# A change to a kernel

A Trainium2 kernel in Tile for eight cores. Each change is traced through the code before it is run; then its result is given, and at the end why.

## The inputs

From the reference program:

~~~python
D_MODEL = 1024
BATCH = 1
SEQ = 256
DEPTH = 2
N_MIXERS = 2
N_ATTN_LAYERS = (DEPTH + 1) // 2
N_RET_LAYERS = DEPTH // 2
NORM_EPS = 1e-6
N_NORMS = 6
D_FF = 2816
DILATED_GROUPS = ((128, 1), (512, 4), (2048, 16))
N_GROUPS = len(DILATED_GROUPS)
H_A = 16
DH_A = 64
D_A = H_A * DH_A
ATTN_IN_COLS = N_GROUPS * 3 * D_A
BLK = 64
NEG_INF = -1e30
NUM_BUCKETS = 32
REL_MAX_DISTANCE = 1024
H_R = 4
DK_R = D_MODEL // H_R
DV_R = 2 * D_MODEL // H_R
D_V = H_R * DV_R
RET_IN_COLS = 2 * H_R * DK_R + 3 * D_V
RET_CHUNK = 128
ROPE_BASE = 10000.0
kernel_name = "hybrid_dilated_attn_retention_macaron"
_drawn_inputs = setup_float32
def setup_float32(seed: int = 0) -> dict:
    key = jax.random.key(0)
    ks = jax.random.split(key, 12)
    f32 = jnp.float32
    x = jax.random.normal(ks[0], (BATCH, SEQ, D_MODEL), f32)
    norm_gains = 1.0 + 0.05 * jax.random.normal(ks[1], (DEPTH, N_NORMS, D_MODEL), f32)
    ffn_w_gate = jax.random.normal(ks[2], (DEPTH, 2, D_MODEL, D_FF), f32) * D_MODEL ** -0.5
    ffn_w_up = jax.random.normal(ks[3], (DEPTH, 2, D_MODEL, D_FF), f32) * D_MODEL ** -0.5
    ffn_w_down = jax.random.normal(ks[4], (DEPTH, 2, D_FF, D_MODEL), f32) * D_FF ** -0.5
    attn_w_in = jax.random.normal(ks[5], (N_ATTN_LAYERS, D_MODEL, ATTN_IN_COLS), f32) * D_MODEL ** -0.5
    attn_w_out = jax.random.normal(ks[6], (N_ATTN_LAYERS, D_A, D_MODEL), f32) * D_A ** -0.5
    rel_bias = 0.5 * jax.random.normal(ks[7], (N_GROUPS * H_A, NUM_BUCKETS), f32)
    ret_w_in = jax.random.normal(ks[8], (N_RET_LAYERS, D_MODEL, RET_IN_COLS), f32) * D_MODEL ** -0.5
    ret_w_out = jax.random.normal(ks[9], (N_RET_LAYERS, D_V, D_MODEL), f32) * D_V ** -0.5
    base = -(5.0 + jnp.arange(H_R, dtype=f32)) * math.log(2.0)
    ret_decay_logit = base[None, None, :] + 0.1 * jax.random.normal(ks[10], (N_RET_LAYERS, 2, H_R), f32)
    return {"x": x, "norm_gains": norm_gains, "ffn_w_gate": ffn_w_gate, "ffn_w_up": ffn_w_up,
            "ffn_w_down": ffn_w_down, "attn_w_in": attn_w_in, "attn_w_out": attn_w_out,
            "rel_bias": rel_bias, "ret_w_in": ret_w_in, "ret_w_out": ret_w_out,
            "ret_decay_logit": ret_decay_logit}
def setup_float32(seed=0):
    import zlib
    import numpy as np
    out = dict(_drawn_inputs(seed))
    spreads = {}
    factors = {}
    for name, (base, spread) in spreads.items():
        noise = np.random.default_rng([zlib.crc32(name.encode()), seed]).standard_normal(out[name].shape)
        drawn = base * np.exp(spread * noise) if base else spread * noise
        out[name] = __import__('jax').numpy.asarray(drawn.astype(out[name].dtype))
    for name, factor in factors.items():
        out[name] = (out[name] * factor).astype(out[name].dtype)
    return out
def setup_inputs():
    return {k: jnp.asarray(v).astype(jnp.bfloat16) for k, v in setup_float32(0).items()}
~~~

## The kernel

This version passes the check below.

~~~python
import math
import numpy as np
import concourse.bass as bass
import concourse.tile as tile
from concourse import mybir
G8 = [list(range(8))]
BF = mybir.dt.bfloat16
F32 = mybir.dt.float32
I32 = mybir.dt.int32
A = mybir.AluOpType
AF = mybir.ActivationFunctionType
AX = mybir.AxisListType
EPS = 1e-6
MAGIC = 1597463007.0
_C = (1.87625699, -1.25139632, 0.375139998)
CR = _C[2]
K0, K1 = _C[0] / CR, _C[1] / CR
D = 1024
FF = 352
CH = ((0, 128), (128, 128), (256, 96))
def input_shard_spec():
    c8 = ("core_a", "core_b", "hbm")
    return {
        "ffn_w_gate": (None, None, None, c8),
        "ffn_w_up": (None, None, None, c8),
        "ffn_w_down": (None, None, c8, None),
        "attn_w_out": (None, c8, None),
        "ret_w_out": (None, ("core_a", "core_b"), None),
        "ret_decay_logit": (None, None, ("core_a", "core_b")),
    }
def _bf16(a):
    import ml_dtypes
    return np.ascontiguousarray(np.asarray(a, dtype=np.float32).astype(ml_dtypes.bfloat16))
def _buckets(rel):
    half, max_exact = 16, 8
    n = np.abs(rel)
    large = max_exact + (np.log(np.maximum(n, 1) / max_exact) / np.log(1024 / max_exact) * (half - max_exact)).astype(
        np.int64
    )
    large = np.minimum(large, half - 1)
    return (rel > 0) * half + np.where(n < max_exact, n, large)
def _bias_table():
    variants = [(0, -1), (0, 0), (0, 1), (1, 0), (2, 0)]
    out = np.zeros((33, 5, 256), np.float32)
    dil = (1, 4, 16)
    for v, (g, sh) in enumerate(variants):
        for m in range(256):
            delta = 2 * (m - 127) + sh
            ok = delta % dil[g] == 0 and abs(delta) <= 64 * dil[g] and m < 255
            if ok:
                out[int(_buckets(np.array([delta]))[0]), v, m] = 1.0
            else:
                out[32, v, m] = -1e30
    return out
def _rope_tables():
    inv = 1.0 / (10000.0 ** np.linspace(0.0, 1.0, 128))
    inv = inv.astype(np.float32)
    out = np.zeros((2, 128, 2, 128), np.float32)
    for t in range(2):
        pos = (2 * np.arange(128) + t).astype(np.float32)
        ang = (inv[:, None] * pos[None, :]).astype(np.float32)
        out[t, :, 0] = np.cos(ang.astype(np.float64))
        out[t, :, 1] = np.sin(ang.astype(np.float64))
    return out
def _decay_tables():
    out = np.zeros((2, 128, 4, 2, 128), np.float32)
    j = np.arange(128)[:, None]
    i = np.arange(128)[None, :]
    for t in range(2):
        for s in range(2):
            diff = 2 * (i - j) + t - s
            out[t, :, 0, s] = np.maximum(diff, 0)
            out[t, :, 1, s] = (diff >= 0) / 16.0
            out[t, :, 2, s] = np.maximum(-diff, 0)
            out[t, :, 3, s] = (diff <= 0) / 16.0
    return out
def kernel(tc: tile.TileContext, ins: dict, outs: list) -> None:
    nc = tc.nc
    consts = dict(
        bias=nc.inline_tensor(_bf16(_bias_table().reshape(33, 1280)), name="bias_onehot"),
        rope=nc.inline_tensor(np.ascontiguousarray(_rope_tables().reshape(256, 256)), name="rope_tab"),
        decay=nc.inline_tensor(_bf16(_decay_tables().reshape(256, 1024)), name="decay_tab"),
        ident=nc.inline_tensor(
            _bf16(np.concatenate([np.eye(128), np.eye(128)[::-1]], axis=1)), name="ident_tab"
        ),
    )
    with (
        tc.sbuf_pool(name="wts", bufs=1) as wp,
        tc.sbuf_pool(name="wk", bufs=2) as wk,
        tc.psum_pool(name="ps", bufs=1) as ps,
        tc.tile_pool(name="dr", bufs=1, space=bass.MemoryType.DRAM) as dr,
        tc.manual_schedule(
            engines={
                mybir.EngineType.PE, mybir.EngineType.DVE, mybir.EngineType.Activation, mybir.EngineType.SP
            }
        ),
    ):
        _body(tc, ins, outs, consts, wp, wk, ps, dr)
def _body(tc, ins, outs, consts, wp, wk, ps, dr):
    nc = tc.nc
    PE, V, S, Gp, SY = nc.tensor, nc.vector, nc.scalar, nc.gpsimd, nc.sync
    pid = SY.partition_id()
    own_t = SY.snap(pid % 2)
    head = SY.snap(pid // 2)
    flight = []
    def ld(out, in_, depth=3):
        d = SY.dma_start(out=out, in_=in_)
        if len(flight) >= depth:
            tc.add_manual_dep(
                d.ins,
                flight[-depth],
                mybir.DependencyInfo(mybir.DependencyClass.Sync, mybir.DependencyReason.DATA),
                reason="loads in flight",
            )
        flight.append(d.ins.name)
    xin = wp.tile([128, 2, D], BF, name="xin")
    xsrc = ins["x"][0].rearrange("(i t) d -> i t d", t=2)
    ld(xin[:, 0], xsrc[:, 0], 9)
    idt = wp.tile([128, 256], BF, name="idt")
    ld(idt[:], consts["ident"][:, :], 9)
    ident, flip = idt[:, 0:128], idt[:, 128:256]
    dl = wp.tile([1, 2], BF, name="dl")
    ld(dl[:], ins["ret_decay_logit"][0].rearrange("a b -> b a"), 9)
    ld(xin[:, 1], xsrc[:, 1], 9)
    graw = wp.tile([128, 12, 8], BF, name="graw")
    gsrc = ins["norm_gains"].rearrange("l n (p k) -> p (l n) k", k=8)
    with nc.allow_non_contiguous_dma(reason="small gain table"):
        ld(graw[:, 0:1], gsrc[:, 0:1], 9)
    wg, wu, wd = {}, {}, {}
    queue = []
    def ldq(out, in_):
        queue.append((out, in_))
    def pump(n, after=None):
        for _ in range(min(n, len(queue))):
            out, in_ = queue.pop(0)
            d = SY.dma_start(out=out, in_=in_)
            if after is not None:
                tc.add_manual_dep(
                    d.ins,
                    after.ins.name,
                    mybir.DependencyInfo(mybir.DependencyClass.Sync, mybir.DependencyReason.DATA),
                    reason="loads follow an exchange",
                )
    def load_ffn(l, f, ld, extra=None):
        slot = l * 2 + f if l * f == 0 else 0
        g_ = wp.tile([128, 8, FF], BF, name=f"wg{l}{f}", tag=f"wg{slot}")
        u_ = wp.tile([128, 8, FF], BF, name=f"wu{l}{f}", tag=f"wu{slot}")
        d_ = wp.tile([128, 3, D], BF, name=f"wd{l}{f}", tag=f"wd{slot}")
        for dst, src in ((g_, ins["ffn_w_gate"]), (u_, ins["ffn_w_up"])):
            sv = src[l, f].rearrange("(p k) f -> p k f", k=8)
            for k in range(0, 8, 4):
                ld(dst[:, k : k + 4], sv[:, k : k + 4])
        if extra is not None:
            extra()
        ds_ = ins["ffn_w_down"][l, f]
        for c, (c0, n) in enumerate(CH):
            ld(d_[:n, c], ds_[c0 : c0 + n])
        wg[l, f], wu[l, f], wd[l, f] = g_, u_, d_
    xown = wp.tile([32, D], BF, name="xown")
    oh = wp.tile([33, 1280], BF, name="oh")
    rb = wp.tile([33, 3, 2], BF, name="rb")
    V.memset(rb[32:33], 1.0)
    def load_small():
        ld(xown[:], ins["x"][0, bass.ds(pid * 32, 32), :], 9)
        ld(oh[:], consts["bias"][:, :], 9)
        with nc.allow_non_contiguous_dma(reason="small tables"):
            for g in range(3):
                ld(rb[0:32, g], ins["rel_bias"][bass.ds(pid * 2 + 16 * g, 2), :].rearrange("r b -> b r"), 9)
            ld(graw[:, 1:12], gsrc[:, 1:12], 9)
    load_ffn(0, 0, lambda o, i: ld(o, i, 9), load_small)
    wqkv = wp.tile([128, 9, 8, 128], BF, name="wqkv")
    qsrc = ins["attn_w_in"][0].rearrange("(p k) (c f) -> p c k f", k=8, f=1024)
    for n, c in enumerate((1, 0, 4, 3, 7, 6, 2, 5, 8)):
        (ldq if n >= 5 else ld)(wqkv[:, c], qsrc[:, c, :, bass.ds(pid * 128, 128)])
    bias = wp.tile([128, 2, 6, 128], BF, name="bias")
    scr = dr.tile([10, 256], BF, name="scr")
    tbs = wp.tile([2, 5, 256], BF, name="tbs")
    wao = wp.tile([128, D], BF, name="wao")
    def queue_bias():
        for h in range(2):
            ldq(bias[:, h, 0:5], bass.AP(scr[:].tensor, scr[:].offset + h * 1280, [[1, 128], [256, 5], [1, 128]]))
    def queue_rest():
        ldq(wao[:], ins["attn_w_out"][0])
        load_ffn(0, 1, ldq)
        ldq(dtab[:], consts["decay"][bass.ds(own_t * 128, 128), :].rearrange("p (c s n) -> p c s n", c=4, s=2))
        load_ffn(1, 0, ldq)
        ldq(rtab[:], consts["rope"][:, :].rearrange("(t p) (c n) -> p t c n", t=2, c=2))
        ldq(rtq[:], consts["rope"][bass.ds(own_t * 128, 128), :].rearrange("p (c n) -> p c n", c=2))
        rsrc = ins["ret_w_in"][0].rearrange("(p k) f -> p k f", k=8)
        for t_, base, n in ((wrk, 1024, 256), (wrv, 2048, 512), (wrq, 0, 256), (wrf, 4096, 512), (wrb, 6144, 512)):
            step = 1024 // n
            for k in range(0, 8, step):
                ldq(t_[:, k : k + step], rsrc[:, k : k + step, bass.ds(head * n + base, n)])
        for c in range(4):
            ldq(wro[:, c], ins["ret_w_out"][0, c * 128 : c * 128 + 128])
        load_ffn(1, 1, ldq)
    rtab = wp.tile([128, 2, 2, 128], F32, name="rtab")
    rtq = wp.tile([128, 2, 128], F32, name="rtq")
    dtab = wp.tile([128, 4, 2, 128], BF, name="dtab")
    wrq = wp.tile([128, 8, 256], BF, name="wrq")
    wrk = wp.tile([128, 8, 256], BF, name="wrk")
    wrr = wp.tile([128, 3, 8, 512], BF, name="wrr")
    wrv, wrf, wrb = (wrr[:, i] for i in range(3))
    wro = wp.tile([128, 4, D], BF, name="wro")
    ones = wp.tile([128, 128], BF, name="ones")
    V.memset(ones[:], 1.0 / D)
    one = wp.tile([128, 128], BF, name="one")
    V.memset(one[:], 1.0)
    onesf = wp.tile([128, 128], F32, name="onesf")
    V.memset(onesf[:], 1.0)
    onef = onesf[0:1, 0:1]
    epsr = wp.tile([1, 128], F32, name="epsr")
    V.memset(epsr[:], EPS)
    onerow = onesf[0:1, 0:16]
    def warm(n):
        pw = ps.tile([128, 4, 128], F32, name="pw", tag="gu", bufs=3)
        for i in range(n):
            PE.matmul(
                pw[:], ones[:], ones[:].unsqueeze(1).to_broadcast([128, 4, 128]), start=(i == 0), stop=(i == n - 1)
            )
    def table(func, after):
        d = S.preload_act_table(func)
        if after is not None:
            tc.add_manual_dep(
                d.ins,
                after.ins.name,
                mybir.DependencyInfo(mybir.DependencyClass.NoSync, mybir.DependencyReason.DATA),
                reason="table order",
            )
    def newton(m, n, fill=()):
        fill = list(fill)
        def tmp(nm):
            return wk.tile([128, n], F32, name=nm, tag=f"{nm}_{n}")
        def gap():
            if fill:
                fill.pop(0)()
        y, a, z, p1, r = (tmp(x) for x in ("nw_y", "nw_a", "nw_z", "nw_p", "nw_r"))
        V.tensor_scalar(
            out=y[:].bitcast(I32), in0=m.bitcast(I32), scalar1=-0.5, scalar2=MAGIC, op0=A.mult, op1=A.add
        )
        V.tensor_tensor(out=a[:], in0=y[:], in1=y[:], op=A.mult)
        gap()
        V.tensor_tensor(out=z[:], in0=a[:], in1=m, op=A.mult)
        gap()
        V.scalar_tensor_tensor(out=p1[:], in0=z[:], scalar=K1, in1=z[:], op0=A.add, op1=A.mult)
        gap()
        V.scalar_tensor_tensor(out=r[:], in0=p1[:], scalar=K0, in1=y[:], op0=A.add, op1=A.mult)
        return r
    table(AF.Exp, None)
    warm(5)
    pdl = ps.tile([128, 2], F32, name="pdl", tag="st", bufs=2)
    PE.matmul(pdl[:], one[0:1, :], dl[:], start=True, stop=True)
    edl = wp.tile([128, 2], F32, name="edl")
    d = S.activation(out=edl[:], in_=pdl[:], func=AF.Exp)
    table(AF.Ln, d)
    lg = wp.tile([128, 2], F32, name="lg")
    d = S.activation(out=lg[:], in_=edl[:], func=AF.Ln, scale=-1.0, bias=1.0)
    gain = wp.tile([128, 12, 8], F32, name="gain")
    V.tensor_copy(gain[:, 0], graw[:, 0])
    def gb(l, n):
        return gain[:, l * 6 + n].unsqueeze(2)
    def gb2(l, n):
        return gain2[:, l * 6 + n].unsqueeze(2)
    def new_hm():
        return wk.tile([128, 2, 8, 128], BF, name="hm")
    def kj(hm, t, k):
        return hm[:, t].rearrange("p r (k j) -> p r k j", k=8)[:, :, k, :]
    def jk(hm, t, k):
        return hm[:, t].rearrange("p r (j k) -> p (r j) k", k=8)[:, :, k]
    hm0 = wk.tile([128, 8, 2, 128], BF, name="hm")
    for t in range(2):
        src = xin[:, t].rearrange("i (p k) -> i k p", k=8)
        for hf in range(2):
            tag, bufs = (("dn", 2), ("dn", 2), ("sm", 1), ("st", 2))[t * 2 + hf]
            pt = ps.tile([128, 4, 128], BF, name="pt", tag=tag, bufs=bufs)
            for k in range(4):
                PE.transpose(pt[:, k], src[:, hf * 4 + k], ident)
            if hf == 0:
                V.tensor_tensor(
                    out=hm0[:, 0:4, t], in0=pt[:], in1=gain[:, 0, 0:4].unsqueeze(2).to_broadcast([128, 4, 128]),
                    op=A.mult,
                )
            else:
                for k in range(4):
                    d = S.activation(
                        out=hm0[:, 4 + k, t], in_=pt[:, k], func=AF.Copy, scale=gain[:, 0, 4 + k : 5 + k]
                    )
        if t == 0:
            warm(2)
    ssq = wp.tile([128, 2], F32, name="ssq")
    xsq, xsq2 = (wrr[:, i, 0:2].rearrange("p a b -> p (a b)") for i in range(2))
    d = S.activation(out=xsq, in_=xin[:, 0], func=AF.Square, accum_out=ssq[:, 0:1])
    table(AF.Silu, d)
    V.scalar_tensor_tensor(
        out=xsq2, in0=xin[:, 1], scalar=1.0, in1=xin[:, 1], op0=A.mult, op1=A.mult, accum_out=ssq[:, 1:2]
    )
    ms0 = wp.tile([128, 2], F32, name="ms0")
    V.tensor_scalar(out=ms0[:], in0=ssq[:], scalar1=1.0 / D, scalar2=EPS, op0=A.mult, op1=A.add)
    r0 = newton(ms0[:], 2)
    r0d = wk.tile([128, 2, 128], F32, name="r0d", tag="f256", bufs=5)
    for t in range(2):
        V.tensor_scalar(out=r0d[:, t], in0=ident, scalar1=r0[:, t : t + 1], scalar2=None, op0=A.mult)
    for i, f in ((1, 0.5 * CR), (2, 1.0), (3, CR), (4, 1.0), (5, 0.5 * CR), (6, 1.0), (7, 0.5 * CR), (8, 1.0),
                 (9, CR), (10, 1.0), (11, 0.5 * CR)):
        Gp.tensor_scalar(out=gain[:, i], in0=graw[:, i], scalar1=f, scalar2=None, op0=A.mult)
    gain2 = wp.tile([128, 11, 8], F32, name="gain2")
    Gp.tensor_tensor(out=gain2[:], in0=gain[:, 0:11], in1=gain[:, 1:12], op=A.mult)
    def exchange(dst, src, stream, **how):
        with tc.collective(replica_groups=G8, shared_outs=[dst], sems=1, stream=stream) as cc:
            (sem,) = cc.sems
            inc = cc.remote_dma_broadcast_einops(dst, src, remote_sem=sem, **how)
            cc.wait_inc(sem, inc, acquire=[dst])
    def a2a(part, t):
        recv = wk.tile([128, 8, 128], BF, name=f"recv{t}", bufs=1)
        exchange(recv[:], part[:].rearrange("p s k j -> p s (k j)"), f"s{t}", rearrange="R p S f -> S p R f")
        return recv
    def ag(dst, src, stream):
        exchange(dst, src, stream, repeat="R p f -> S p R f")
    def evict_bank(pds, part, q, fn):
        o = part[:, :, q * 4 : q * 4 + 4, :].rearrange("p s k j -> p k s j")
        return fn(o, pds[q][:].rearrange("p k (s j) -> p k s j", s=8))
    def evict_part(pds, part):
        ev = []
        for q in range(2):
            o = part[:, :, q * 4 : q * 4 + 4, :].rearrange("p s k j -> p k s j")
            i = pds[q][:].rearrange("p k (s j) -> p k s j", s=8)
            ev.append(V.tensor_copy(o, i) if q == 0 else S.activation(out=o, in_=i, func=AF.Copy))
        return ev
    def new_pds():
        return [ps.tile([128, 4, 128], F32, name=f"pd{q}", tag="dn", bufs=2) for q in range(2)]
    xT = [None, None]
    def own_rows():
        pto = ps.tile([128, 8, 32], BF, name="pto", tag="st", bufs=2)
        osrc = xown[:].rearrange("r (p k) -> r k p", k=8)
        for k in range(8):
            PE.transpose(pto[:, k], osrc[:, k], ident[0:32, 0:32])
        for t in range(2):
            x_ = wk.tile([128, 8, 16], F32, name=f"xT{t}")
            V.tensor_copy(x_[:], pto[:].rearrange("p k (j t) -> p t k j", t=2)[:, t])
            xT[t] = x_
    B3 = [128, 8, 16]
    def mean_sq(src, t, eps):
        st = ps.tile([128, 16], F32, name="st", tag="st", bufs=2)
        PE.matmul(st[:], epsr[:], eps, start=True, stop=False)
        sq = wk.tile(B3, BF, name=f"sq{t}")
        S.activation(out=sq[:], in_=src, func=AF.Square)
        def mm():
            for k in range(8):
                PE.matmul(st[:], ones[:], sq[:, k], start=False, stop=(k == 7))
            return st
        return mm
    def residual_gain(t, pre):
        xg = wk.tile(B3, F32, name=f"xg{t}", bufs=1)
        Gp.tensor_tensor(out=xg[:], in0=xT[t][:], in1=gb(*pre).to_broadcast(B3), op=A.mult)
        return xg
    def chain(t, recv, slots, post, pre, m_prev, nxt, mixer=False, loads=0):
        hm, s, ms = nxt
        if pre is not None:
            xg = residual_gain(t, pre)
        sm = ps.tile(B3, F32, name="sm", tag="sm", bufs=1)
        for n, r in enumerate(slots):
            PE.matmul(
                sm[:], ident, recv[:, r].rearrange("p (k j) -> p k j", k=8),
                start=(n == 0), stop=(n == len(slots) - 1),
            )
        mm = mean_sq(sm[:], t, onerow if m_prev is None else m_prev[0:1, :])
        if pre is not None:
            hgg = wk.tile(B3, F32, name=f"hgg{t}", bufs=1)
            V.tensor_tensor(out=hgg[:], in0=sm[:], in1=gb2(*post).to_broadcast(B3), op=A.mult)
        hg = wk.tile(B3, F32, name=f"hg{t}", bufs=1)
        V.tensor_tensor(out=hg[:], in0=sm[:], in1=gb(*post).to_broadcast(B3), op=A.mult)
        fill = list((yield) or ())
        def gap():
            if fill:
                fill.pop(0)()
        st = mm()
        rs = newton(st[:], 16, fill[:3])
        fill = fill[3:]
        gap()
        rb_ = rs[:].unsqueeze(1).to_broadcast(B3)
        hr = wk.tile(B3, F32, name=f"hr{t}", bufs=1)
        x_ = wk.tile(B3, F32 if pre is not None else BF, name=f"xT{t}" if pre is not None else f"xo{t}")
        if pre is not None:
            hr2 = wk.tile(B3, F32, name=f"hr2{t}", bufs=1)
            V.tensor_tensor(out=hr2[:], in0=hgg[:], in1=rb_, op=A.mult)
            Gp.tensor_tensor(out=hr[:], in0=hg[:], in1=rb_, op=A.mult)
            gap()
            snd = wk.tile([128, 128], BF, name=f"snd{t}")
            so = snd[:].rearrange("p (j k) -> p k j", k=8) if mixer else snd[:].rearrange("p (k j) -> p k j", k=8)
            d = V.tensor_tensor(out=so, in0=hr2[:], in1=xg[:], op=A.add)
            ag(hm[:, t], snd[:], f"s{t}")
            pump(loads, d)
        while fill:
            gap()
        yield
        if pre is not None:
            Gp.tensor_tensor(out=x_[:], in0=hr[:], in1=xT[t][:], op=A.add)
        else:
            V.tensor_tensor(out=hr[:], in0=hg[:], in1=rb_, op=A.mult)
            V.tensor_tensor(out=x_[:], in0=hr[:], in1=xT[t][:], op=A.add)
        xT[t] = x_
        if pre is not None:
            mm2 = mean_sq(x_[:], t, onerow)
        yield
        if pre is not None:
            st2 = mm2()
        fill = yield
        if pre is not None:
            r2 = newton(st2[:], 16, fill or ())
            ag(s[:, t], r2[:], f"q{t}")
            S.copy(ms[t][:], st2[0:1, :])
        yield
    def run(gen):
        for _ in gen:
            pass
    def out_rows(t):
        row = wk.tile([16, 128, 8], BF, name="row")
        for hf in range(2):
            pr = ps.tile([16, 4, 128], BF, name="pr", tag="gu", bufs=3)
            for k in range(4):
                PE.transpose(pr[:, k], xT[t][:, hf * 4 + k], ident)
            o = row[:, :, hf * 4 : hf * 4 + 4].rearrange("r p k -> r k p")
            if hf == 0:
                V.tensor_copy(o, pr[:])
            else:
                S.activation(out=o, in_=pr[:], func=AF.Copy)
        big = (wqkv, wrr)[t][0:16].rearrange("p a b c -> p (a b c)")[:, 0 : 8 * D]
        every = big.rearrange("p (r d) -> p r d", r=8)
        ag(every, row[:].rearrange("r p k -> r (p k)"), f"s{t}")
        SY.dma_start(out=outs[0][0].rearrange("(r j t) d -> t j r d", r=8, t=2)[t], in_=every)
    def new_stage():
        return (
            new_hm(),
            wk.tile([128, 2, 8, 16], F32, name="sall"),
            [wk.tile([1, 16], F32, name=f"ms{t}") for t in range(2)],
        )
    def gate_up(l, f, t, stage):
        hm, s, _ = stage
        h = wk.tile([128, 3, 128], BF, name=f"h{t}")
        sb = s[:, t].rearrange("p r j -> p (r j)")
        pgs, sls = {}, {}
        def mm(c, which):
            c0, n = CH[c]
            if which == 0:
                pgs[c] = ps.tile([128, 2, 128], F32, name="pg", tag="gu", bufs=3)
            w_ = (wg, wu)[which][l, f]
            for k in range(8):
                PE.matmul(pgs[c][:n, which], w_[:, k, c0 : c0 + n], kj(hm, t, k), start=(k == 0), stop=(k == 7))
        def gs(c):
            n = CH[c][1]
            gs_ = wk.tile([128, 128], F32, name="gs", tag="gs", bufs=3)
            V.tensor_tensor(out=gs_[:n], in0=pgs[c][:n, 0], in1=sb[:n], op=A.mult)
            sls[c] = wk.tile([128, 128], BF, name="sl", tag="sl", bufs=3)
            S.activation(out=sls[c][:n], in_=gs_[:n], func=AF.Silu, scale=CR)
        def hh(c):
            n = CH[c][1]
            V.tensor_tensor(out=h[:n, c], in0=pgs[c][:n, 1], in1=sls[c][:n], op=A.mult)
        return mm, gs, hh, h
    def down_mm(pds, l, f, h, c):
        c0, n = CH[c]
        wv = wd[l, f][:n, c].rearrange("q (p k) -> q k p", k=8)
        for kk in range(8):
            PE.matmul(
                pds[kk // 4][:, kk % 4], wv[:, kk], h[:n, c],
                start=(c == 0 and kk % 4 == 0), stop=(c == 2 and kk % 4 == 3),
            )
    def down_out(pds, t, loads):
        part = wk.tile([128, 8, 8, 16], BF, name=f"part{t}", bufs=1)
        ev = evict_part(pds, part)
        recv = a2a(part, t)
        pump(loads, ev[-1])
        return recv
    def down(l, f, t, h, loads=0):
        pds = new_pds()
        for c in range(3):
            down_mm(pds, l, f, h, c)
        return down_out(pds, t, loads)
    def half(l, f, t, stage, other, loads):
        mm, gs, hh, h = gate_up(l, f, t, stage)
        order = [(c, w_) for c in range(3) for w_ in range(2)]
        for u in order[:3]:
            mm(*u)
        next(other)
        mm(*order[3])
        def last():
            mm(*order[4])
            mm(*order[5])
            gs(2)
        other.send([lambda: gs(0), lambda: gs(1), lambda: hh(0), last, lambda: hh(1), lambda: hh(2)])
        pds = new_pds()
        down_mm(pds, l, f, h, 0)
        next(other)
        down_mm(pds, l, f, h, 1)
        next(other)
        down_mm(pds, l, f, h, 2)
        part = wk.tile([128, 8, 8, 16], BF, name=f"part{t}", bufs=1)
        evict_bank(pds, part, 0, S.copy)
        ev = evict_bank(pds, part, 1, S.copy)
        recv = a2a(part, t)
        pump(loads, ev)
        next(other)
        return recv
    def ffn(l, f, stage, p1, post, pre, mixer=False, loads=0, out_rows=None):
        nxt = new_stage() if pre is not None else (None, None, None)
        rc0 = half(l, f, 0, stage, p1, loads)
        n0 = chain(0, rc0, range(8), post, pre, stage[2][0], nxt, mixer, loads)
        rc1 = half(l, f, 1, stage, n0, loads)
        if out_rows is not None:
            out_rows(0)
        n1 = chain(1, rc1, range(8), post, pre, stage[2][1], nxt, mixer, loads)
        return nxt, n1
    stage0 = new_stage()
    stage = new_stage()
    s0 = stage0[1][:].rearrange("p t r j -> p (t r j)")
    pgs = [ps.tile([128, 2, 256], F32, name="pg0", tag="gu", bufs=3) for _ in CH]
    for k in range(8):
        for c, (c0, n) in enumerate(CH):
            PE.matmul(
                pgs[c][:n, 0], wg[0, 0][:, k, c0 : c0 + n], hm0[:, k].rearrange("p t n -> p (t n)"),
                start=(k == 0), stop=(k == 7),
            )
    prs = ps.tile([128, 256], F32, name="prs", tag="st", bufs=2)
    hh = wk.tile([128, 3, 2, 128], BF, name="hh", bufs=1)
    pus = []
    for c, (c0, n) in enumerate(CH):
        pu = ps.tile([128, 256], F32, name="pu", tag=("dn", "dn", "sm")[c], bufs=(2, 2, 1)[c])
        for k in range(8):
            PE.matmul(
                pu[:n], wu[0, 0][:, k, c0 : c0 + n], hm0[:, k].rearrange("p t n -> p (t n)"),
                start=(k == 0), stop=(k == 7),
            )
        pus.append(pu)
        if c == 0:
            PE.matmul(prs[:], onesf[:], r0d[:].rearrange("p t n -> p (t n)"), start=True, stop=True)
            V.tensor_copy(s0, prs[:])
    sl0 = []
    for c, (c0, n) in enumerate(CH):
        gs = wk.tile([128, 256], F32, name="gs0", tag="f256", bufs=5)
        V.tensor_tensor(out=gs[:n], in0=pgs[c][:n, 0], in1=s0[:n], op=A.mult)
        sl = wk.tile([128, 256], BF, name="sl0", bufs=3)
        dsl = S.activation(out=sl[:n], in_=gs[:n], func=AF.Silu, scale=CR)
        sl0.append(sl)
    for c, (c0, n) in enumerate(CH):
        V.tensor_tensor(out=hh[:n, c].rearrange("p t n -> p (t n)"), in0=pus[c][:n], in1=sl0[c][:n], op=A.mult)
    own_rows()
    for g, v0, nv in ((0, 0, 2), (0, 2, 1), (1, 3, 1), (2, 4, 1)):
        pb = ps.tile([2, 512], F32, name="pb", tag="gu", bufs=3)
        PE.matmul(pb[:, : nv * 256], rb[:, g], oh[:, v0 * 256 : (v0 + nv) * 256], start=True, stop=True)
        S.activation(
            out=tbs[:, v0 : v0 + nv], in_=pb[:, : nv * 256].rearrange("p (v m) -> p v m", v=nv), func=AF.Copy
        )
    table(AF.Exp, dsl)
    mms = [mean_sq(xT[t][:], t, onerow) for t in range(2)]
    SY.dma_start(out=scr[:].rearrange("(h v) m -> h v m", h=2), in_=tbs[:])
    queue_bias()
    queue_rest()
    rc0 = down(0, 0, 0, hh[:, :, 0], 1)
    for t in range(2):
        st2 = mms[t]()
        S.copy(stage0[2][t][:], st2[0:1, :])
    n0 = chain(0, rc0, range(8), (0, 1), (0, 2), stage0[2][0], stage, True, 1)
    rc1 = down(0, 0, 1, hh[:, :, 1], 1)
    p1 = chain(1, rc1, range(8), (0, 1), (0, 2), stage0[2][1], stage, True, 1)
    next(n0)
    run(n0)
    hm, s, ms = stage
    qT = wp.tile([128, 3, 2, 128], BF, name="qT")
    kT = wp.tile([128, 3, 2, 128], BF, name="kT")
    vv = wp.tile([128, 2, 384], BF, name="vv")
    def s_column(row):
        pc = ps.tile([128, 1], F32, name="pc", tag="st", bufs=2)
        PE.matmul(pc[:], row, onef, start=True, stop=True)
        sc_ = wk.tile([128, 1], F32, name="scol", bufs=4)
        V.tensor_scalar(out=sc_[:], in0=pc[:], scalar1=CR, scalar2=None, op0=A.mult)
        return sc_
    def qk(t, g, tag, bufs):
        st_ = s[:, t].rearrange("p r j -> p (r j)")
        pq = ps.tile([128, 2, 128], F32, name="pq", tag=tag, bufs=bufs)
        for w_ in (1, 0):
            for k in range(8):
                PE.matmul(pq[:, w_], wqkv[:, g * 3 + w_, k], jk(hm, t, k), start=(k == 0), stop=(k == 7))
        def ev(w_):
            V.scalar_tensor_tensor(
                out=(kT if w_ else qT)[:, g, t], in0=pq[:, w_], scalar=CR if w_ else 0.125 * CR, in1=st_,
                op0=A.mult, op1=A.mult,
            )
        return [lambda: ev(1), lambda: ev(0)]
    def values(t):
        pv = ps.tile([128, 3, 128], F32, name="pv", tag="dn", bufs=2)
        for g in range(3):
            for k in range(8):
                PE.matmul(
                    pv[:, g], jk(hm, t, k), wqkv[:, g * 3 + 2, k], start=(g == 0 and k == 0), stop=(g == 2 and k == 7)
                )
        scol = s_column(s[0:1, t].rearrange("p r j -> p (r j)"))
        return S.activation(out=vv[:, t], in_=pv[:].rearrange("p g f -> p (g f)"), func=AF.Copy, scale=scol[:])
    diags, pTs, pds_ = {}, {}, {}
    def bias_of(t, h, c):
        return bias[:, h, (1, 2, 3, 4)[c] if t == 0 else (0, 1, 3, 4)[c]]
    KT = ((0, 0), (0, 1), (1, None), (2, None))
    def scores(t, h):
        hs_ = slice(h * 64, h * 64 + 64)
        sc = ps.tile([128, 4, 128], F32, name="sc", tag="gu", bufs=3)
        if t == 0:
            PE.matmul(sc[:], flip, bias[:, h, 1:5], start=True, stop=False)
        else:
            bv = bias[:, h].rearrange("p (a b) n -> p a (b n)", a=2)[:, :, 0:256]
            PE.matmul(sc[:].rearrange("p (a b) n -> p a (b n)", a=2), flip, bv, start=True, stop=False)
        PE.matmul(sc[:, 0:2], qT[hs_, 0, t], kT[hs_, 0], start=False, stop=False)
        PE.matmul(sc[:, 2], qT[hs_, 1, t], kT[hs_, 1, t], start=False, stop=False)
        PE.matmul(sc[:, 3], qT[hs_, 2, t], kT[hs_, 2, t], start=False, stop=True)
        nm = wk.tile([128, 1], F32, name="nm", bufs=4)
        V.reduce_max(out=nm[:], in_=sc[:].rearrange("p a b -> p (a b)"), axis=AX.X)
        dg = wk.tile([128, 128], BF, name="dg", bufs=4)
        V.tensor_scalar(out=dg[:], in0=ident, scalar1=nm[:], scalar2=-1.0, op0=A.mult, op1=A.mult)
        diags[t, h] = dg
    def scores_t(t, h):
        hs_ = slice(h * 64, h * 64 + 64)
        sc = ps.tile([128, 4, 128], F32, name="sct", tag="gu", bufs=3)
        for c, (g, kt) in enumerate(KT):
            PE.matmul(sc[:, c], bias_of(t, h, c), flip, start=(c == 0), stop=False)
            PE.matmul(sc[:, c], kT[hs_, g, t if kt is None else kt], qT[hs_, g, t], start=False, stop=False)
        pds_[t, h] = sc
    def probs(t, h):
        sc = pds_[t, h]
        PE.matmul(sc[:], one[:], diags[t, h][:].unsqueeze(1).to_broadcast([128, 4, 128]), start=False, stop=True)
        pT = wk.tile([128, 4, 128], BF, name="pT", tag="b512", bufs=8)
        d = S.activation(
            out=pT[:].rearrange("p a b -> p (a b)"), in_=sc[:].rearrange("p a b -> p (a b)"), func=AF.Exp
        )
        pTs[t, h] = pT
        return d
    pos = {}
    def weighted(t, h):
        if h == 0:
            pos[t] = ps.tile([128, 2, 128], F32, name="po", tag="dn", bufs=2)
        hs_ = slice(h * 64, h * 64 + 64)
        for c in range(4):
            PE.matmul(pos[t][hs_, 1], one[:, 0:64], pTs[t, h][:, c], start=(c == 0), stop=False)
        for c, (g, kt) in enumerate(KT):
            PE.matmul(
                pos[t][hs_, 0], vv[:, t if kt is None else kt, g * 128 + h * 64 : g * 128 + h * 64 + 64],
                pTs[t, h][:, c], start=False, stop=(c == 3),
            )
        if h == 1:
            rec = wk.tile([128, 128], F32, name="rec")
            V.reciprocal(out=rec[:], in_=pos[t][:, 1])
            V.tensor_tensor(out=oT[:, t], in0=pos[t][:, 0], in1=rec[:], op=A.mult)
    def out_proj(t):
        part = wk.tile([128, 8, 8, 16], BF, name=f"part{t}", bufs=1)
        pds = [ps.tile([128, 4, 128], F32, name=f"pda{q}", tag="gu", bufs=3) for q in range(2)]
        wv = wao[:].rearrange("q (p k) -> q k p", k=8)
        for kk in range(8):
            PE.matmul(pds[kk // 4][:, kk % 4], wv[:, kk], oT[:, t], start=True, stop=True)
        ev = evict_part(pds, part)
        r = a2a(part, t)
        pump(2, ev[-1])
        return r, ev[-1]
    oT = wp.tile([128, 2, 128], BF, name="oT")
    nxt = new_stage()
    next(p1)
    e0 = qk(0, 0, "gu", 3)
    next(p1)
    e1 = qk(0, 1, "gu", 3)
    for e in e0:
        e()
    next(p1)
    e2 = qk(0, 2, "gu", 3)
    for e in e1:
        e()
    next(p1)
    next(p1)
    for e in e2:
        e()
    vev = values(0)
    pump(10, vev)
    def now(ev):
        for e in ev:
            e()
    now(qk(1, 0, "dn", 2))
    scores(0, 0)
    now(qk(1, 1, "dn", 2))
    scores(0, 1)
    scores_t(0, 0)
    now(qk(1, 2, "dn", 2))
    probs(0, 0)
    scores_t(0, 1)
    values(1)
    probs(0, 1)
    scores(1, 0)
    weighted(0, 0)
    scores(1, 1)
    scores_t(1, 0)
    weighted(0, 1)
    probs(1, 0)
    scores_t(1, 1)
    rc0, _ = out_proj(0)
    n0 = chain(0, rc0, range(8), (0, 3), (0, 4), None, nxt, loads=2)
    probs(1, 1)
    weighted(1, 0)
    weighted(1, 1)
    rc1, dev = out_proj(1)
    p1 = chain(1, rc1, range(8), (0, 3), (0, 4), None, nxt, loads=2)
    next(n0)
    next(n0)
    dmask = wp.tile([128, 2, 2, 128], F32, name="dmask")
    for dd in range(2):
        ex = wk.tile([128, 2, 128], F32, name="ex", tag="f256", bufs=5)
        dex = S.activation(out=ex[:], in_=dtab[:, 2 * dd], func=AF.Exp, scale=lg[:, dd : dd + 1])
        V.tensor_tensor(out=dmask[:, dd], in0=ex[:], in1=dtab[:, 2 * dd + 1], op=A.mult)
    table(AF.Silu, dex)
    run(n0)
    stage = nxt
    stage, p1 = ffn(0, 1, stage, p1, (0, 5), (1, 0), loads=3)
    stage, p1 = ffn(1, 0, stage, p1, (1, 1), (1, 2), True, loads=3)
    hm, s, ms = stage
    rkT = wp.tile([128, 2, 2, 128], BF, name="rkT")
    rqT = wp.tile([128, 2, 128], BF, name="rqT")
    rv = wp.tile([128, 2, 512], BF, name="rv")
    T2 = [128, 2, 128]
    def rope(pk, tab, scale, out):
        ts_ = wk.tile(T2, F32, name="rt", tag="f256", bufs=5)
        V.tensor_tensor(out=ts_[:], in0=tab, in1=scale.unsqueeze(1).to_broadcast(T2), op=A.mult)
        a_ = wk.tile(T2, F32, name="ra", tag="f256", bufs=5)
        V.tensor_tensor(out=a_[:], in0=pk[:], in1=ts_[:, 0].unsqueeze(1).to_broadcast(T2), op=A.mult)
        b_ = wk.tile(T2, F32, name="rb_", tag="f256", bufs=5)
        V.tensor_tensor(out=b_[:], in0=pk[:], in1=ts_[:, 1].unsqueeze(1).to_broadcast(T2), op=A.mult)
        V.tensor_tensor(out=out[0], in0=a_[:, 0], in1=b_[:, 1], op=A.subtract)
        V.tensor_tensor(out=out[1], in0=b_[:, 0], in1=a_[:, 1], op=A.add)
    def key(t, c, pk):
        for k in range(8):
            PE.matmul(pk[:, c], wrk[:, k, c * 128 : c * 128 + 128], jk(hm, t, k), start=(k == 0), stop=(k == 7))
    def value(t):
        pv = ps.tile([128, 512], F32, name="prv", tag="dn", bufs=2)
        for k in range(8):
            PE.matmul(pv[:], jk(hm, t, k), wrv[:, k], start=(k == 0), stop=(k == 7))
        return pv
    def value_out(t, pv):
        scol = s_column(s[0:1, t].rearrange("p r j -> p (r j)"))
        S.activation(out=rv[:, t], in_=pv[:], func=AF.Copy, scale=scol[:])
    pidv = V.partition_id()
    ot = V.snap(pidv % 2)
    next(p1)
    pk = ps.tile(T2, F32, name="pk", tag="gu", bufs=3)
    key(0, 0, pk)
    next(p1)
    key(0, 1, pk)
    next(p1)
    pv = value(0)
    run(p1)
    rope(pk, rtab[:, 0], s[:, 0].rearrange("p r j -> p (r j)"), [rkT[:, c, 0] for c in range(2)])
    value_out(0, pv)
    hmo = wp.tile([128, 8, 128], BF, name="hmo")
    V.tensor_copy(hmo[:].unsqueeze(1), hm[:, bass.ds(ot, 1)])
    def hmo_k(k):
        return hmo[:].rearrange("p r (j k) -> p (r j) k", k=8)[:, :, k]
    pk = ps.tile(T2, F32, name="pk", tag="gu", bufs=3)
    key(1, 0, pk)
    key(1, 1, pk)
    pq = ps.tile(T2, F32, name="prq", tag="gu", bufs=3)
    for c in range(2):
        for k in range(8):
            PE.matmul(pq[:, c], wrq[:, k, c * 128 : c * 128 + 128], hmo_k(k), start=(k == 0), stop=(k == 7))
    so = wp.tile([128, 8, 16], F32, name="so")
    V.tensor_copy(so[:].unsqueeze(1), s[:, bass.ds(ot, 1)])
    rope(pk, rtab[:, 1], s[:, 1].rearrange("p r j -> p (r j)"), [rkT[:, c, 1] for c in range(2)])
    rope(pq, rtq[:], so[:].rearrange("p r j -> p (r j)"), [rqT[:, c] for c in range(2)])
    pv = value(1)
    value_out(1, pv)
    scol = s_column(so[0:1].rearrange("p r j -> p (r j)"))
    sg = [wk.tile([128, 512], BF, name=f"sg{dd}", tag="b512", bufs=8) for dd in range(2)]
    def gate(dd, w_):
        for hf in range(2):
            pg = ps.tile([128, 256], F32, name="prg", tag="gu", bufs=3)
            for k in range(8):
                PE.matmul(pg[:], hmo_k(k), w_[:, k, hf * 256 : hf * 256 + 256], start=(k == 0), stop=(k == 7))
            S.activation(out=sg[dd][:, hf * 256 : hf * 256 + 256], in_=pg[:], func=AF.Silu, scale=scol[:])
    gate(0, wrf)
    pS = ps.tile(T2, F32, name="pS", tag="gu", bufs=3)
    for s_i in range(2):
        for c in range(2):
            PE.matmul(pS[:, s_i], rkT[:, c, s_i], rqT[:, c], start=(c == 0), stop=(c == 1))
    ams = []
    for dd in range(2):
        am = wk.tile(T2, BF, name="am")
        V.tensor_tensor(out=am[:], in0=pS[:], in1=dmask[:, dd], op=A.mult)
        ams.append(am)
    pys = []
    mv = wp.tile([128, 2, 2], F32, name="mv")
    for dd in range(2):
        py = ps.tile([128, 512], F32, name="py", tag="dn", bufs=2)
        for s_i in range(2):
            PE.matmul(py[:], ams[dd][:, s_i], rv[:, s_i], start=(s_i == 0), stop=(s_i == 1))
        bs = wk.tile([128, 6], F32, name="bs")
        V.bn_stats(out=bs[:], in_=py[:])
        V.bn_aggr(out=mv[:, dd], in_=bs[:])
        pys.append(py)
    gate(1, wrb)
    mvar = wp.tile([128, 2], F32, name="mvar")
    V.tensor_scalar(out=mvar[:], in0=mv[:, :, 1], scalar1=EPS, scalar2=None, op0=A.add)
    rr = newton(mvar[:], 2)
    rs2 = wp.tile([128, 2], F32, name="rs2")
    V.tensor_scalar(out=rs2[:], in0=rr[:], scalar1=CR, scalar2=None, op0=A.mult)
    yn = []
    for dd in range(2):
        y_ = wk.tile([128, 512], BF, name="yn", tag="b512", bufs=8)
        V.tensor_scalar(
            out=y_[:], in0=pys[dd][:], scalar1=mv[:, dd, 0:1], scalar2=rs2[:, dd : dd + 1],
            op0=A.subtract, op1=A.mult,
        )
        yn.append(y_)
    zz = [wk.tile([128, 512], BF, name=f"zz{dd}", tag="b512", bufs=8) for dd in range(2)]
    for dd in range(2):
        for hf in range(2):
            sl_ = slice(hf * 256, hf * 256 + 256)
            V.tensor_tensor(out=zz[dd][:, sl_], in0=yn[dd][:, sl_], in1=sg[dd][:, sl_], op=A.mult)
    yT = wp.tile([128, 4, 128], BF, name="yT")
    for hf in range(2):
        pT = ps.tile([128, 2, 128], F32, name="pyT", tag="dn", bufs=2)
        for c in range(2):
            cc_ = slice((hf * 2 + c) * 128, (hf * 2 + c) * 128 + 128)
            for dd in range(2):
                PE.matmul(pT[:, c], zz[dd][:, cc_], ident, start=(dd == 0), stop=(dd == 1))
        if hf == 0:
            V.tensor_copy(yT[:, 0:2], pT[:])
        else:
            S.activation(out=yT[:, 2:4], in_=pT[:], func=AF.Copy)
    part = wk.tile([128, 8, 8, 16], BF, name="part0", bufs=1)
    pds = new_pds()
    for kk in range(8):
        for c in range(4):
            wv = wro[:, c].rearrange("q (p k) -> q k p", k=8)
            PE.matmul(pds[kk // 4][:, kk % 4], wv[:, kk], yT[:, c], start=(c == 0), stop=(c == 3))
    ev = evict_part(pds, part)
    recv = a2a(part, 0)
    pump(99, ev[-1])
    nxt = new_stage()
    n0 = chain(0, recv, [2 * hh for hh in range(4)], (1, 3), (1, 4), None, nxt)
    p1 = chain(1, recv, [2 * hh + 1 for hh in range(4)], (1, 3), (1, 4), None, nxt)
    run(n0)
    _, p1 = ffn(1, 1, nxt, p1, (1, 5), None, out_rows=out_rows)
    run(p1)
    out_rows(1)
~~~

## The check

Each version is built for the chip and then run in the instruction-level simulator with its race detector on. The run must end, and the outputs must be finite and agree with the reference within bounds. A version can fail by a data race, a semaphore race, a deadlock, NaN or inf, wrong values, a read of memory that it has not written, or a refusal by the build. The simulator fills memory that was never written with NaN and refuses most reads of bytes that still belong to an earlier tile. Tile gives a tile its slot at its first write; tiles of one tag take their slots in the order in which the code first writes them, while other ready work may be reordered; a deadlock over slots is found when the kernel is built. The race detector takes semaphore waits and drains, with what follows from them, as order. Queue order serves between TensorE's matmuls and transposes, except in the row-tile case below; on another engine it does not order a compute instruction's write after an earlier compute instruction's read, whatever the distance. It also counts as data races, when nothing orders them, two engines on one PSUM bank and 32-partition quadrant, reads included; two matmuls from different row tiles of one tiling mode into one bank and quadrant; and two Pool instructions in which different Q7 cores both read or both write the same 16 partitions, the cores being counted from each operand's start partition. A wait on an engine's compute instruction covers its earlier compute instructions. Most reads of SBUF or PSUM bytes last written under another tensor's name are refused, padding included.

## Change 1, to the kernel above

~~~diff
--- before.py
+++ after.py
@@ -353,7 +353,7 @@
         xg = wk.tile(B3, F32, name=f"xg{t}", bufs=1)
         Gp.tensor_tensor(out=xg[:], in0=xT[t][:], in1=gb(*pre).to_broadcast(B3), op=A.mult)
         return xg
-    def chain(t, recv, slots, post, pre, m_prev, nxt, mixer=False, loads=0):
+    def chain(t, recv, slots, post, pre, m_prev, nxt, mixer=False, loads=(0, 0)):
         hm, s, ms = nxt
         if pre is not None:
             xg = residual_gain(t, pre)
@@ -369,11 +369,14 @@
             V.tensor_tensor(out=hgg[:], in0=sm[:], in1=gb2(*post).to_broadcast(B3), op=A.mult)
         hg = wk.tile(B3, F32, name=f"hg{t}", bufs=1)
         V.tensor_tensor(out=hg[:], in0=sm[:], in1=gb(*post).to_broadcast(B3), op=A.mult)
-        fill = list((yield) or ())
+        pe_work, fill = (yield) or (None, ())
+        fill = list(fill)
         def gap():
             if fill:
                 fill.pop(0)()
         st = mm()
+        if pe_work is not None:
+            pe_work()
         rs = newton(st[:], 16, fill[:3])
         fill = fill[3:]
         gap()
@@ -389,7 +392,7 @@
             so = snd[:].rearrange("p (j k) -> p k j", k=8) if mixer else snd[:].rearrange("p (k j) -> p k j", k=8)
             d = V.tensor_tensor(out=so, in0=hr2[:], in1=xg[:], op=A.add)
             ag(hm[:, t], snd[:], f"s{t}")
-            pump(loads, d)
+            pump(loads[0], d)
         while fill:
             gap()
         yield
@@ -439,12 +442,12 @@
         h = wk.tile([128, 3, 128], BF, name=f"h{t}")
         sb = s[:, t].rearrange("p r j -> p (r j)")
         pgs, sls = {}, {}
-        def mm(c, which):
+        def mm(c, which, ks=range(8)):
             c0, n = CH[c]
-            if which == 0:
+            if which == 0 and ks[0] == 0:
                 pgs[c] = ps.tile([128, 2, 128], F32, name="pg", tag="gu", bufs=3)
             w_ = (wg, wu)[which][l, f]
-            for k in range(8):
+            for k in ks:
                 PE.matmul(pgs[c][:n, which], w_[:, k, c0 : c0 + n], kj(hm, t, k), start=(k == 0), stop=(k == 7))
         def gs(c):
             n = CH[c][1]
@@ -481,12 +484,13 @@
         for u in order[:3]:
             mm(*u)
         next(other)
-        mm(*order[3])
+        mm(*order[3], range(4))
         def last():
+            mm(*order[3], range(4, 8))
             mm(*order[4])
             mm(*order[5])
-            gs(2)
-        other.send([lambda: gs(0), lambda: gs(1), lambda: hh(0), last, lambda: hh(1), lambda: hh(2)])
+        other.send((last, [lambda: gs(0), lambda: gs(1), lambda: hh(0), lambda: gs(2), lambda: hh(1)]))
+        hh(2)
         pds = new_pds()
         down_mm(pds, l, f, h, 0)
         next(other)
@@ -497,10 +501,10 @@
         evict_bank(pds, part, 0, S.copy)
         ev = evict_bank(pds, part, 1, S.copy)
         recv = a2a(part, t)
-        pump(loads, ev)
+        pump(loads[1], ev)
         next(other)
         return recv
-    def ffn(l, f, stage, p1, post, pre, mixer=False, loads=0, out_rows=None):
+    def ffn(l, f, stage, p1, post, pre, mixer=False, loads=(0, 0), out_rows=None):
         nxt = new_stage() if pre is not None else (None, None, None)
         rc0 = half(l, f, 0, stage, p1, loads)
         n0 = chain(0, rc0, range(8), post, pre, stage[2][0], nxt, mixer, loads)
@@ -558,9 +562,9 @@
     for t in range(2):
         st2 = mms[t]()
         S.copy(stage0[2][t][:], st2[0:1, :])
-    n0 = chain(0, rc0, range(8), (0, 1), (0, 2), stage0[2][0], stage, True, 1)
+    n0 = chain(0, rc0, range(8), (0, 1), (0, 2), stage0[2][0], stage, True, (1, 1))
     rc1 = down(0, 0, 1, hh[:, :, 1], 1)
-    p1 = chain(1, rc1, range(8), (0, 1), (0, 2), stage0[2][1], stage, True, 1)
+    p1 = chain(1, rc1, range(8), (0, 1), (0, 2), stage0[2][1], stage, True, (1, 1))
     next(n0)
     run(n0)
     hm, s, ms = stage
@@ -673,7 +677,7 @@
     for e in e2:
         e()
     vev = values(0)
-    pump(10, vev)
+    pump(14, vev)
     def now(ev):
         for e in ev:
             e()
@@ -695,12 +699,12 @@
     probs(1, 0)
     scores_t(1, 1)
     rc0, _ = out_proj(0)
-    n0 = chain(0, rc0, range(8), (0, 3), (0, 4), None, nxt, loads=2)
+    n0 = chain(0, rc0, range(8), (0, 3), (0, 4), None, nxt, loads=(1, 3))
     probs(1, 1)
     weighted(1, 0)
     weighted(1, 1)
     rc1, dev = out_proj(1)
-    p1 = chain(1, rc1, range(8), (0, 3), (0, 4), None, nxt, loads=2)
+    p1 = chain(1, rc1, range(8), (0, 3), (0, 4), None, nxt, loads=(1, 3))
     next(n0)
     next(n0)
     dmask = wp.tile([128, 2, 2, 128], F32, name="dmask")
@@ -711,8 +715,8 @@
     table(AF.Silu, dex)
     run(n0)
     stage = nxt
-    stage, p1 = ffn(0, 1, stage, p1, (0, 5), (1, 0), loads=3)
-    stage, p1 = ffn(1, 0, stage, p1, (1, 1), (1, 2), True, loads=3)
+    stage, p1 = ffn(0, 1, stage, p1, (0, 5), (1, 0), loads=(1, 3))
+    stage, p1 = ffn(1, 0, stage, p1, (1, 1), (1, 2), True, loads=(1, 3))
     hm, s, ms = stage
     rkT = wp.tile([128, 2, 2, 128], BF, name="rkT")
     rqT = wp.tile([128, 2, 128], BF, name="rqT")
~~~

### Trace

1. The hunks in order.
 - `chain` takes `loads=(0, 0)`; its first `yield` now unpacks `(pe_work, fill)`, and `pe_work()` runs after `mm()` and before `newton`. Touches the PSUM tags `st` and `gu`.
 - In `chain`, `pump(loads[0], d)`: load queue.
 - In `gate_up`, `mm(c, which, ks)` splits the k loop: tag `gu`.
 - In `half`, `order[3]` is cut into k 0..3 and k 4..7, `last` loses `gs(2)`, `send` carries a pair, and `hh(2)` comes after it.
 - `half` calls `pump(loads[1], ev)`; `ffn` takes a pair.
 - The two (0,0) chains take `(1, 1)`.
 - `pump(10, vev)` becomes `pump(14, vev)`.
 - The attention chains go from 2 to `(1, 3)`, and both `ffn` calls from 3 to `(1, 3)`.

2. Does the generator protocol still line up? `half` does `next(other)`, reaching the first `yield`; `send((last, [...]))` makes that yield return a pair. Callers using `next` or `run` deliver None, so `(None, ())` is unpacked. After `send` the generator stops at the yield behind `while fill`. The three later `next` calls reach the yield after `mean_sq`, then `fill = yield`, then the final one. The count matches the five yields.

3. Are the fills in a legal order? `newton` takes `gs(0)`, `gs(1)`, `hh(0)`. The following `gap()` takes `gs(2)`, the next takes `hh(1)`, and `half` then runs `hh(2)`. With `pre` None, `while fill` takes `hh(1)`. `gs(2)` reads `pgs[2][:n, 0]`, written in `last` by `order[4]`, which `pe_work()` has already issued. `hh(2)` reads `sls[2]`, set by `gs(2)`, and `pgs[2]`'s second half from `order[5]`. `h[:n, 2]` is written before `down_mm(pds, l, f, h, 2)`. Every producer precedes its reader.

4. Does the split group lose its partial sum? `order[3]` is `(1, 1)`: `pgs[1]` exists from `(1, 0)`, and `which == 0` is false, so no new tile is made. k = 0 has `start=True`, k = 1..3 and 4..7 have False, and k = 7 stops. Between k = 3 and k = 4 only `mm()` runs on TensorE, eight matmuls into an `st` bank with `start=False`. The Trainium skill's PSUM page says a first matmul clears bits only in its own 2 KiB bank; no start falls in the bank of `pgs[1]` in between. `gs(1)` reads that bank only after `last` in the code, as does `hh(1)`. The sum survives.

5. Can `last` stall on a slot? `pgs[2]` is the third `gu` tile of this half with `bufs=3`. The tile three back was last read by an instruction earlier in the code (the previous half's `hh(2)`, or a reader in the attention part). TensorE therefore waits only on earlier DVE or ScalarE work, and `newton`'s wait on `st` needs only the earlier `mm()`. No cycle appears.

6. The load counts need a full sum, since a tile in `queue` is written only when a pump issues it. Queue positions:
 - 1–4: `wqkv` c = 6, 2, 5, 8 (n = 5..8).
 - 5–6: `bias`, two heads.
 - 7: `wao`.
 - 8–14: `load_ffn(0, 1)`, which is 2 + 2 + 3.
 - 15: `dtab`.
 - 16–22: `load_ffn(1, 0)`.
 - 23 `rtab`, 24 `rtq`.
 - `step = 1024 // n` is 4 for n = 256 (two loads) and 2 for n = 512 (four): `wrk` 25–26, `wrv` 27–30, `wrq` 31–32, `wrf` 33–36, `wrb` 37–40.
 - 41–44: `wro`, four loads.
 - 45–51: `load_ffn(1, 1)`.

7. Running totals after the change. `down(0, 0, 0, ..., 1)` gives 1 and `down(0, 0, 1, ..., 1)` gives 2. `run(n0)` pumps `loads[0]` = 1, giving 3. The second `next(p1)` gives 4, before `qk(0, 2, ...)` and `values(0)` read c = 6, 2, 5, 8. `pump(14, vev)` gives 18, covering `bias`, `wao`, the whole of `load_ffn(0, 1)` and `dtab`. The two `out_proj` calls `pump(2, ev[-1])` each, giving 20 and 22. The second `next(n0)` gives 23. All attention and `ffn(0, 1)` reads are covered.

8. Continuing through the feed-forwards. `ffn(0, 1)`, first half: `send` into p1 gives 24, `pump(loads[1], ev)` gives 27. Second half: 28, then 31. `ffn(1, 0)`, first half: 32, 35; second half: 36, 39. Its weights end at position 22, so they were issued in time. The retention part runs `next(p1)` twice; the second pumps 1, giving 40. `wrk`, `wrv`, `wrq`, `wrf`, `wrb`, `rtab` and `rtq` all lie at or below 40, so `gate(1, wrb)` reads written bytes.

9. What issues positions 41–44? After that second `next(p1)` the rest of p1 has no pump, and the next pump in the code is `pump(99, ev[-1])`, which stands after `ev = evict_part(pds, part)`. Before it stands
 `PE.matmul(pds[kk // 4][:, kk % 4], wv[:, kk], yT[:, c], start=(c == 0), stop=(c == 3))`
 with `wv = wro[:, c].rearrange(...)`. At that point the queue still holds all four `wro` loads, so all 32 matmuls read `wro` with no writer traced.

10. Checking the sum against the passing version: 1 + 1 + 1 + 1 + 10 + 2 + 2 = 18, the attention chains 2 + 2 = 22, four halves of 3 = 34, and ffn chains 3 × 4 = 46, the last in retention's p1. 46 covers `wro` up to 44. After the change: 4 + 14 + 4 + 2 + 12 + 4 = 40. The six chains drop from 16 loads to 6, while the fixed pump gains only 4; the net loss of 6 falls on `wro` and two loads of `load_ffn(1, 1)`, which `pump(99)` recovers for the latter before `ffn(1, 1)`.

11. Does any other line write `wro`? It is `wp.tile([128, 4, D], BF, name="wro")`, a name of its own with no memset and no shared tag; its only writer is `ldq(wro[:, c], ...)`. Its later loads also wait, by `after`, on the eviction that depends on these very matmuls, so no reordering can bring them ahead.

12. Weighing: the generator change, split accumulation, slots and fill order close. The `wro` read is certain on every schedule and core. It is the first read of a tile whose first write comes later in the code, so the forecast is a read of never-written memory. The build tripping over a tile without a slot, or NaN reaching the output, would be other faces of the same fault.

Verdict before the run: it reads memory that it has not written, or goes out of bounds (chance of passing: 3 in 100).

### Result

The version read memory that it had not written, or went out of bounds.

~~~text
concourse.bass_interp.WorkerFailure: Worker process crashed during simulation: 1 (exit code 1), 2 (exit code 1), 3 (exit code 1), 4 (exit code 1), 5 (exit code 1), 6 (exit code 1), 7 (exit code 1), 8 (exit code 1)
Worker 1 raised RuntimeError: Attempt to read data for sbuf tensor wro_154 (id: 26) accessed memory that's uninitialized
(The other workers' errors are in this exception's `raised`, and on stderr.)
~~~

## Trying a fix

Step 9 found this: the message's `wro_154` is the `wro` tile, queue positions 41–44, while the pumps ahead of its matmuls stop at 40. At least four more loads must be issued; `ffn(1, 0)` pumps after every earlier deadline, and two halves with three more each give 46.

~~~diff
--- before.py
+++ after.py
@@ -717,5 +717,5 @@
     stage = nxt
     stage, p1 = ffn(0, 1, stage, p1, (0, 5), (1, 0), loads=(1, 3))
-    stage, p1 = ffn(1, 0, stage, p1, (1, 1), (1, 2), True, loads=(1, 3))
+    stage, p1 = ffn(1, 0, stage, p1, (1, 1), (1, 2), True, loads=(1, 6))
     hm, s, ms = stage
     rkT = wp.tile([128, 2, 2, 128], BF, name="rkT")
~~~

From 31 the totals run 32, 38, 39, 45 and, in retention's `p1`, 46, so all four `wro` loads precede their readers. Loads 45 and 46 go to slot 0, last read by the first feed-forward, and `pump(99)` keeps five, as in the passing version. No tile is added. The remaining risk is a fault in the split `order[3]` or the new fill order that the early stop may have hidden. Chance of passing: 93 in 100.

The patched version passed the check.

The run confirms that the forecast order, 46 loads by retention's second `next(p1)`, reads no unwritten bytes in the simulator; it was not run on a chip. It tested neither the split `order[3]` nor the new fill order alone. The patch cures the fault and gives up only the count of three in `ffn(1, 0)`'s halves. By the count, a pump of at least four loads in retention before the `wro` matmuls would also serve. "`ffn(1, 0)` pumps after every earlier deadline" is false as a general statement: the first pump in its first half, `pump(loads[0], d)` of the chain that `ffn(0, 1)` left, precedes the first read of `wd[1, 0]`. The two `pump(loads[1], ev)` calls that the patch enlarges come after that read.

## Why change 1 failed

The check's rule decides the case: a read of memory that the version has not written fails it. A load in `queue` becomes a write only when a pump pops it. Before the change the chains' own pumps protected these lines, with two loads to spare. The 3 in the attention chains' `(1, 3)` is used nowhere, since `chain` never reads `loads[1]`. A chip would be harmed too (not run): by the code, the projection would multiply by whatever SBUF held.

The trace in hindsight. The forecast was right, by the real cause. Steps 6 to 9 decided it, and their queue positions and running totals recount correctly. There are two slips, and neither changes the verdict. Step 8 says that the retention part runs `next(p1)` twice; the code runs it three times and then `run(p1)`, but only the second of these calls pumps, so the total stands. The other is step 5: the tile three back was last read by "the previous half's `hh(2)`, or a reader in the attention part". For the first half of `ffn(1, 1)`, three `gu` tiles before `pgs[2]` is the last `prg` of `gate(1, wrb)`, read by its `S.activation`; that too is earlier in the code, so the conclusion stands. The patched version keeps the generator protocol, the split k loop and the fill order, and it passes, which settles those doubts for the simulator.

To carry over. When a change moves load counts among several pump calls of one queue, total the loads issued before each buffer's first read and compare with that buffer's position in the queue.
